# A change to a kernel

A Trainium2 kernel in Tile. Each change is traced through the code before it is run; then its result is given, and at the end why.

## The inputs

From the reference program:

~~~python
D_MODEL = 2048
BATCH = 1
SEQ = 256
DEPTH = 1
A_HEADS = 8
A_HEAD_DIM = 128
A_WIDTH = A_HEADS * A_HEAD_DIM
MOBA_BLOCK = 256
MOBA_TOPK = 3
MOBA_Q_CHUNK = 16
REL_BUCKETS = 32
REL_MAX_EXACT = 16
REL_MAX_DIST = 128
B_HEADS = 8
B_KEY_DIM = 128
B_VAL_DIM = 128
B_FWIDTH = B_HEADS * B_KEY_DIM
B_IWIDTH = B_HEADS * B_VAL_DIM
HGRN_CHUNK = 64
D_FF = ((8 * D_MODEL // 3 + 255) // 256) * 256
PLE_DIM = 256
NORM_EPS = 1e-6
IN_SIZES = (A_WIDTH, A_WIDTH, A_WIDTH, B_FWIDTH, B_FWIDTH, B_IWIDTH, B_IWIDTH, D_MODEL, D_MODEL)
IN_WIDTH = sum(IN_SIZES)
kernel_name = "hybrid_moba_hgrn2_gated_block"
_first_inputs = setup_inputs
_narrow_inputs = setup_inputs
_drawn_inputs = setup_inputs
def setup_inputs(seed: int = 0) -> dict:
    key = jax.random.key(seed)
    ks = jax.random.split(key, 16)
    def w(k, shape, fan_in):
        return jax.random.normal(k, shape, jnp.float32) * fan_in ** -0.5
    def gain(k, shape):
        return 1.0 + 0.01 * jax.random.normal(k, shape, jnp.float32)
    return {
        "x": jax.random.normal(ks[0], (BATCH, SEQ, D_MODEL), jnp.float32),
        "p": jax.random.normal(ks[1], (DEPTH, BATCH, SEQ, PLE_DIM), jnp.float32),
        "norm_mix": gain(ks[2], (DEPTH, D_MODEL)),
        "w_in": w(ks[3], (DEPTH, D_MODEL, IN_WIDTH), D_MODEL),
        "hgrn_norm": gain(ks[4], (DEPTH, B_IWIDTH)),
        "w_proj_a": w(ks[5], (DEPTH, A_WIDTH, D_MODEL), A_WIDTH),
        "w_proj_b": w(ks[6], (DEPTH, B_IWIDTH, D_MODEL), B_IWIDTH),
        "w_out": w(ks[7], (DEPTH, D_MODEL, D_MODEL), D_MODEL),
        "norm_ffn": gain(ks[8], (DEPTH, D_MODEL)),
        "w_gate_up": w(ks[9], (DEPTH, D_MODEL, 2 * D_FF), D_MODEL),
        "w_down": w(ks[10], (DEPTH, D_FF, D_MODEL), D_FF),
        "w_ple": w(ks[11], (DEPTH, PLE_DIM, D_MODEL), PLE_DIM),
        "w_ple_gate": w(ks[12], (DEPTH, D_MODEL, D_MODEL), D_MODEL),
        "rel_bias": 0.1 * jax.random.normal(ks[13], (REL_BUCKETS, A_HEADS), jnp.float32),
        "hgrn_lb_logits": 0.1 * jax.random.normal(ks[14], (DEPTH + 1, B_FWIDTH), jnp.float32),
        "norm_final": gain(ks[15], (D_MODEL,)),
    }
def setup_inputs(seed=0):
    import zlib
    import numpy as np
    out = dict(_first_inputs(seed))
    spreads = {}
    factors = {}
    for name, (base, spread) in spreads.items():
        noise = np.random.default_rng([zlib.crc32(name.encode()), seed]).standard_normal(out[name].shape)
        drawn = base * np.exp(spread * noise) if base else spread * noise
        out[name] = __import__('jax').numpy.asarray(drawn.astype(out[name].dtype))
    for name, factor in factors.items():
        out[name] = (out[name] * factor).astype(out[name].dtype)
    return out
def setup_inputs(seed=0):
    out = dict(_narrow_inputs(seed))
    wider = {'norm_mix': 8.38,
     'hgrn_norm': 12.0,
     'norm_ffn': 9.83,
     'rel_bias': 7.03,
     'norm_final': 6.19}
    for name, times in wider.items():
        mean = out[name].mean()
        out[name] = (mean + times * (out[name] - mean)).astype(out[name].dtype)
    return out
def setup_inputs(seed=0):
    import zlib
    import numpy as np
    out = dict(_drawn_inputs(seed))
    spreads = {}
    factors = {}
    for name, (base, spread) in spreads.items():
        noise = np.random.default_rng([zlib.crc32(name.encode()), seed]).standard_normal(out[name].shape)
        drawn = base * np.exp(spread * noise) if base else spread * noise
        out[name] = __import__('jax').numpy.asarray(drawn.astype(out[name].dtype))
    for name, factor in factors.items():
        out[name] = (out[name] * factor).astype(out[name].dtype)
    return out
~~~

## The kernel

This version passes the check below. Parts that the changes do not touch are left out, as marked.

~~~python
import math
from collections import deque
from contextlib import ExitStack
import numpy as np
import concourse.bass as bass
import concourse.tile as tile
from concourse import mybir
from concourse._compat import with_exitstack
from concourse.masks import make_identity
F32 = mybir.dt.float32
F32R = mybir.dt.float32r
AF = mybir.ActivationFunctionType
OP = mybir.AluOpType
AX = mybir.AxisListType
P = 128
D = 2048
# ... lines 17 to 24 left out
def bucket_onehot():
    n = np.arange(SEQ)[::-1]
    large = EXACT + np.floor(np.log(np.maximum(n, EXACT) / EXACT) / math.log(MAX_DIST / EXACT)
                             * (NBUCKET - EXACT) + 1e-9).astype(np.int64)
    b = np.where(n < EXACT, n, np.minimum(large, NBUCKET - 1))
    return (np.arange(NBUCKET)[:, None] == b[None, :]).astype(np.float32)
@with_exitstack
def hybrid_block_kernel(ctx: ExitStack, tc: tile.TileContext, x, p, norm_mix, w_in, hgrn_norm, w_proj_a,
# ... lines 33 to 39 stand in the diff
    wpool = ctx.enter_context(tc.tile_pool(name="wpool", bufs=1))
    dram = ctx.enter_context(tc.tile_pool(name="dram", bufs=1, space=bass.MemoryType.DRAM))
    pg = ctx.enter_context(tc.tile_pool(name="pg", bufs=4, space=bass.MemoryType.PSUM))
    pt = ctx.enter_context(tc.tile_pool(name="pt", bufs=2, space=bass.MemoryType.PSUM))
    pa = ctx.enter_context(tc.tile_pool(name="pa", bufs=2, space=bass.MemoryType.PSUM))
    ctx.enter_context(tc.manual_schedule())
    def region(i, shape, dtype=F32):
        return regs.tile(shape, dtype, tag=f"r{i}", name=f"r{i}")
# ... lines 48 to 52 left out
        return w.rearrange("a k n -> (a k) n") if len(w.shape) == 3 else w
    w_in, w_proj_a, w_proj_b, w_out, w_gate_up, w_down, w_ple, w_ple_gate = map(
        flat, (w_in, w_proj_a, w_proj_b, w_out, w_gate_up, w_down, w_ple, w_ple_gate))
    xd = x.rearrange("b (h p) d -> p (b h) d", p=P)
    pd = p.rearrange("a b (h p) d -> p (a b h) d", p=P)
    od = out.rearrange("b (h p) d -> p (b h) d", p=P)
    def rows(v):
        if len(v.shape) == 1:
# ... lines 61 to 70 stand in the diff
        t = wpool.tile([P, 2, 512], F32, tag="raw", name="raw", bufs=RAW)
        b["raw"][c] = t
# ... lines 73 to 85 stand in the diff
            return
        b, c = chunks[i]
# ... lines 88 to 125 stand in the diff
        return [stage(s) for s in range(n // 2)]
    def split_x(ps, d, j, g0=None, g1=None):
        if g0 is None:
            nc.scalar.copy(d[:, j:j + 2, 0, :], ps)
            nc.vector.tensor_tensor(out=d[:, j:j + 2, 1, :], in0=ps, in1=d[:, j:j + 2, 0, :].bitcast(F32),
                                    op=OP.subtract)
            return
        for k, g in enumerate((g0, g1)):
            nc.scalar.activation(d[:, j + k, 0, :], ps[:, k, :], AF.Copy, scale=g)
            nc.vector.scalar_tensor_tensor(d[:, j + k, 1, :], ps[:, k, :], g, d[:, j + k, 0, :].bitcast(F32),
                                           op0=OP.mult, op1=OP.subtract)
    def rstd(r, ss, count, n):
        v, t = small(n, "rs_v%d" % n), small(n, "rs_t%d" % n)
        nc.vector.tensor_scalar(v, ss, 1.0 / count, EPS, op0=OP.mult, op1=OP.add)
        nc.scalar.activation(t, v, AF.Sqrt)
        nc.vector.reciprocal(r, t)
        nc.vector.tensor_tensor(out=t, in0=r, in1=r, op=OP.mult)
        nc.vector.tensor_tensor(out=t, in0=t, in1=v, op=OP.mult)
        nc.vector.tensor_scalar(t, t, -0.5, 1.5, op0=OP.mult, op1=OP.add)
        nc.vector.tensor_tensor(out=r, in0=r, in1=t, op=OP.mult)
# ... lines 146 to 164 stand in the diff
    tok = {}
    def dest(key, reg, c):
        def get():
            if key not in tok:
                tok[key] = tok_tile(reg)
# ... lines 170 to 186 stand in the diff
        return (name, lambda kt: (store[kt // 4], kt % 4))
    fh = feats("h", hT)
    names = [("q", 8, 0), ("k", 9, 1024), ("v", 10, 2048), ("qb", 13, 3072), ("ib", 14, 5120),
             ("fb", 11, 4096), ("gb", 12, 6144)]
    for nm, reg, c0 in names:
        for c in range(2):
            d = dest(nm, reg, c)
# ... lines 194 to 215 stand in the diff
    sig = lambda g, c, half: tok["sig", g, c // 2][:, half, (c % 2) * 512:(c % 2) * 512 + 512]
# ... lines 217 to 231 stand in the diff
            tok["x", i] = t = tok_tile(15 + i)
            for half in range(2):
# ... lines 234 to 240 stand in the diff
                hi_q.append(reload_x(c // 2))
        return go
    for c in range(4):
        block(w_proj_a, c * 512, ("ya", lambda kt: (yF[kt // 4], kt % 4)), ev_pa(c))
    for c in range(4):
# ... lines 246 to 259 stand in the diff
                hi_q.append(lambda: norm_r(r2, ss[1]))
        return go
    for c in range(4):
# ... lines 263 to 276 stand in the diff
        block(w_gate_up, j * 512, feats("x2", x2F), ev_g)
        block(w_gate_up, D_FF + j * 512, feats("x2", x2F), ev_u, done)
# ... lines 279 to 285 stand in the diff
                hi_q.append(load_final)
        return go
    def load_p():
        t = regs.tile([P, 2, SEQ], F32, tag="r17", name="p_in")
        nc.gpsimd.dma_start(t, pd)
        hi_q.extend(to_feat("p", 0, lambda k, half: t[:, half, k * P:k * P + P], lambda: pfeat, n=2))
    def load_final():
        tok["gf"] = t = region(8, [P, D])
# ... lines 294 to 320 stand in the diff
        b["nk"] = b["w"].shape[0] // P
        b["raw"], b["hl"] = {}, {}
        chunks.extend((b, c) for c in range(b["nk"] // 2))
    def attention():
        scale = 1.0 / math.sqrt(P)
        S = {}
        def head(h):
            q, k, v = tok["q"], tok["k"], tok["v"]
            hs = slice(h * P, h * P + P)
            def s1():
                ps = pt.tile([P, 2, SEQ], F32, name="tp")
                for i, t in enumerate((q, k)):
                    for half in range(2):
                        nc.tensor.transpose(ps[:, i, half * P:half * P + P], t[:, half, hs], ident)
                S["qk"] = regs.tile([P, 2, SEQ], F32, tag="r17", name="qkT")
                nc.scalar.copy(S["qk"], ps)
            def s2():
                ps = pa.tile([P, 512], F32, name="aux")
# ... lines 339 to 341 left out
                S["s"] = s = regs.tile([P, 384], F32, tag="r18", name="probs")
                m, z = S["mz"][:, 0, :], S["mz"][:, 1, :]
                G = tok["G"][:, h, :]
                cut = (slice(0, 128), slice(128, 384))
                nc.vector.scalar_tensor_tensor(s[:, cut[0]], ps[:, cut[0]], scale, G[:, 128:256],
                                               op0=OP.mult, op1=OP.add)
                nc.vector.scalar_tensor_tensor(s[:, cut[1]], ps[:, cut[1]], scale, G,
                                               op0=OP.mult, op1=OP.add)
# ... lines 350 to 355 left out
                for i in range(2):
                    nc.vector.tensor_scalar(s[:, cut[i]], s[:, cut[i]], z[:, i:i + 1], None, op0=OP.mult)
            def s3():
                ps = pt.tile([P, 2, SEQ], F32, name="tp")
                s = S["s"]
                nc.tensor.transpose(ps[:, 0, 0:P], s[:, 0:128], ident)
                nc.tensor.transpose(ps[:, 0, P:], s[:, 128:256], ident)
                nc.tensor.transpose(ps[:, 1, P:], s[:, 256:384], ident)
                S["pT"] = t = regs.tile([P, 384], F32, tag="r16", name="pT")
                nc.scalar.copy(t[:, 0:256], ps[:, 0, :])
                nc.vector.tensor_copy(t[:, 256:384], ps[:, 1, P:])
            def s4():
                ps = pa.tile([P, 512], F32, name="aux")
# ... lines 369 to 372 left out
                d = lazy(yF, h // 4, 4 + h // 4)()
                nc.scalar.copy(d[:, h % 4, 0, :], ps[:, 0:256])
                nc.vector.tensor_tensor(out=d[:, h % 4, 1, :], in0=ps[:, 0:256],
                                        in1=d[:, h % 4, 0, :].bitcast(F32), op=OP.subtract)
                ready.add(("ya", h))
                if h == HEADS - 1:
                    tok["attn_done"] = True
            return [s1, s2, s3, s4]
        def begin():
            S["mz"] = consts.tile([P, 2, 2], F32, name="mz")
# ... lines 383 to 386 left out
    def hgrn():
        W2 = HEADS * SEQ
        S = {}
# ... lines 390 to 392 left out
        def f_stage(g):
            def go():
                if g == 0:
                    S["F"], S["K"] = big(8), big(10)
                ps = pt.tile([P, 2, SEQ], F32, name="tp")
                for i in range(2):
                    h = 2 * g + i
                    for half in range(2):
                        nc.tensor.transpose(ps[:, i, half * P:half * P + P],
                                            tok["fb"][:, half, h * P:h * P + P], ident)
                for i in range(2):
                    h = 2 * g + i
                    nc.vector.tensor_scalar(S["F"][:, h, :], ps[:, i, :], oml_col(h), lb_col(h),
                                            op0=OP.mult, op1=OP.add)
                hs = slice(2 * g, 2 * g + 2)
                nc.vector.tensor_scalar(S["K"][:, hs, :], S["F"][:, hs, :], -1.0, 1.0,
                                        op0=OP.mult, op1=OP.add)
# ... lines 410 to 412 left out
            def go():
                v = S["F"][:, 4 * g:4 * g + 4, :]
                nc.scalar.activation(v, v, AF.Ln)
            return go
        L += [ln_stage(0), ln_stage(1)]
        def scan_stage(g):
            def go():
                if g == 0:
                    S["m"] = m = region(9, [P, 2 * SEQ])
                    nc.gpsimd.memset(m, 1.0)
                    nc.gpsimd.memset(m.rearrange("p (c t) -> p c t", t=64)[:, :, 0:1], 0.0)
                    S["b"] = big(11)
                hs = slice(2 * g, 2 * g + 2)
                nc.vector.tensor_tensor_scan(fl(S["b"][:, hs, :]), S["m"], fl(S["F"][:, hs, :]), 0.0,
                                             op0=OP.mult, op1=OP.add)
            return go
        L += [scan_stage(g) for g in range(4)]
        def e_stage(g):
            def go():
                if g == 0:
                    S["E"], S["dec"] = big(8), consts.tile([P, HEADS, 4], F32, name="dec")
                hs = slice(4 * g, 4 * g + 4)
                nc.scalar.activation(S["E"][:, hs, :], S["b"][:, hs, :], AF.Exp)
                nc.vector.tensor_copy(S["dec"][:, hs, :],
                                      S["E"][:, hs, :].rearrange("p h (c t) -> p h c t", t=64)[:, :, :, 63])
            return go
        def q_stage(g):
            def go():
                if g == 0:
                    S["q"] = big(9)
                ps = pt.tile([P, 2, SEQ], F32, name="tp")
                for i in range(2):
                    h = 2 * g + i
                    for half in range(2):
                        nc.tensor.transpose(ps[:, i, half * P:half * P + P],
                                            tok["qb"][:, half, h * P:h * P + P], ident)
                hs = slice(2 * g, 2 * g + 2)
                nc.vector.tensor_tensor(out=S["q"][:, hs, :], in0=ps, in1=S["E"][:, hs, :], op=OP.mult)
            return go
        def kd_stage(g):
            def go():
                if g == 0:
                    S["E2"], S["kd"] = big(8), big(13)
                hs = slice(4 * g, 4 * g + 4)
                e = S["E2"][:, hs, :]
                nc.scalar.activation(e, S["b"][:, hs, :], AF.Exp, scale=-1.0)
                nc.vector.tensor_tensor(out=S["kd"][:, hs, :], in0=S["K"][:, hs, :], in1=e, op=OP.mult)
            return go
        def ke_stage(g):
            def go():
                if g == 0:
                    S["E3"] = big(8)
                hs = slice(4 * g, 4 * g + 4)
                e, b, k = S["E3"][:, hs, :], S["b"][:, hs, :], S["K"][:, hs, :]
                c4 = lambda t: t.rearrange("p h (c t) -> p (h c) t", t=64)
                last = c4(b)[:, :, 63:64].to_broadcast([P, 16, 64])
                nc.vector.tensor_tensor(out=c4(e), in0=last, in1=c4(b), op=OP.subtract)
                nc.scalar.activation(e, e, AF.Exp)
                nc.vector.tensor_tensor(out=k, in0=k, in1=e, op=OP.mult)
# ... lines 472 to 474 left out
        def kt_stage(g):
            def go():
                if g == 0:
                    S["ke"] = tok_tile(8)
                half, h0 = divmod(4 * g, 8)
                ps = pt.tile([P, 4, P], F32, name="tp")
                for i in range(4):
                    nc.tensor.transpose(ps[:, i, :], S["K"][:, h0 + i, half * P:half * P + P], ident)
                nc.scalar.copy(S["ke"][:, half, h0 * P:h0 * P + 512], ps.rearrange("p h d -> p (h d)"))
            return go
        L += [kt_stage(g) for g in range(4)]
        def a_stage(h):
            def go():
                if h == 0:
                    S["o"], S["tmp"] = tok_tile(11), region(10, [P, 2, 512])
                    S["aT"] = consts.tile([P, 2, 2, 64], F32, name="aT")
                hs = slice(h * P, h * P + P)
                v = tok["ib"]
                ps = pa.tile([P, 512], F32, name="aux")
                p2 = pt.tile([P, 512], F32, name="tp")
                U = [ps[:, 128:256], p2[:, 0:128], ps[:, 256:384]]
                for c in range(4):
                    half, j = divmod(c, 2)
                    cs = slice(c * 64, c * 64 + 64)
                    rs = slice(j * 64, j * 64 + 64)
                    nc.tensor.matmul(ps[rs, half * 64:half * 64 + 64], lhsT=S["kd"][:, h, cs],
                                     rhs=S["q"][:, h, cs], start=True, stop=True)
                for c in range(3):
                    half, j = divmod(c, 2)
                    rs = slice(j * 64, j * 64 + 64)
                    nc.tensor.matmul(U[c], lhsT=S["ke"][rs, half, hs], rhs=v[rs, half, hs],
                                     start=True, stop=True)
                aT, st = S["aT"][:, h % 2], S["tmp"][:, h % 2]
                nc.vector.tensor_tensor(out=aT, in0=ps[:, 0:128].rearrange("p (c t) -> p c t", t=64),
                                        in1=S["mask"][:, None, :].to_broadcast([P, 2, 64]), op=OP.mult)
                nc.scalar.copy(st[:, 0:P], U[0])
                for c in (1, 2):
                    nc.vector.scalar_tensor_tensor(st[:, c * P:c * P + P], st[:, (c - 1) * P:c * P],
                                                   S["dec"][:, h, c:c + 1], U[c],
                                                   op0=OP.mult, op1=OP.add)
            return go
        def o_stage(h):
            def go():
                hs = slice(h * P, h * P + P)
                v = tok["ib"]
                aT, st = S["aT"][:, h % 2], S["tmp"][:, h % 2]
                ps = pa.tile([P, 512], F32, name="aux")
                for c in range(4):
                    half, j = divmod(c, 2)
                    rs = slice(j * 64, j * 64 + 64)
                    o = ps[rs, half * P:half * P + P]
                    nc.tensor.matmul(o, lhsT=aT[rs, half, :], rhs=v[rs, half, hs], start=True, stop=c == 0)
                    if c:
                        nc.tensor.matmul(o, lhsT=S["q"][:, h, c * 64:c * 64 + 64],
                                         rhs=st[:, (c - 1) * P:c * P], start=False, stop=True)
                nc.scalar.copy(S["o"][:, :, hs], ps[:, 0:256].rearrange("p (a d) -> p a d", a=2))
            return go
        def mask_stage():
            S["mask"] = m = consts.tile([P, 64], F32, name="causal")
# ... lines 534 to 538 left out
        L.append(mask_stage)
        for h in range(HEADS):
            L.append(a_stage(h))
            if h:
                L.append(o_stage(h - 1))
        L.append(o_stage(HEADS - 1))
        def sq_stage(half):
            def go():
                if half == 0:
                    S["sq"] = tok_tile(13)
                    S["ss"] = consts.tile([P, 16], F32, name="hss")
                    S["r"] = consts.tile([P, 16], F32, name="hr")
                nc.scalar.activation(S["sq"][:, half, :], S["o"][:, half, :], AF.Square)
                nc.vector.tensor_reduce(S["ss"][:, 8 * half:8 * half + 8],
                                        S["sq"][:, half, :].rearrange("p (h d) -> p h d", d=P),
                                        axis=AX.X, op=OP.add)
            return go
        def y_stage(g):
            def go():
                for i in range(4):
                    half, h = divmod(4 * g + i, 8)
                    hs = slice(h * P, h * P + P)
                    o = S["o"][:, half, hs]
                    nc.vector.scalar_tensor_tensor(o, o, S["r"][:, 8 * half + h:8 * half + h + 1],
                                                   tok["gb"][:, half, hs], op0=OP.mult, op1=OP.mult)
            return go
        L += [sq_stage(0), sq_stage(1), lambda: rstd(S["r"], S["ss"], P, 16)]
        L += [y_stage(g) for g in range(4)]
        for b in range(2):
# ... lines 568 to 607 stand in the diff
        nc.vector.tensor_tensor(out=m, in0=a, in1=b, op=OP.max)
        nc.vector.tensor_tensor(out=e0, in0=a, in1=m, op=OP.subtract)
        nc.vector.tensor_tensor(out=e1, in0=b, in1=m, op=OP.subtract)
        nc.scalar.activation(lbt[:, 0:2, :], lbt[:, 0:2, :], AF.Exp)
        nc.vector.tensor_tensor(out=m, in0=e0, in1=e1, op=OP.add)
        nc.vector.reciprocal(m, m)
        nc.vector.tensor_tensor(out=e0, in0=e0, in1=m, op=OP.mult)
        nc.vector.tensor_scalar(e1, e0, -1.0, 1.0, op0=OP.mult, op1=OP.add)
    lo_q.append(lb_stage)
    def bias_stage():
        ps = pa.tile([P, 512], F32, name="aux")
        nc.tensor.matmul(ps[0:HEADS, 0:SEQ], lhsT=rb, rhs=oh, start=True, stop=True)
        u = regs.tile([HEADS, 384], F32, tag="r17", name="u")
# ... lines 621 to 625 left out
    def rev_stage():
# ... lines 627 to 630 left out
        T["J"] = j = regs.tile([P, P], F32, tag="r18", name="antidiag")
        nc.gpsimd.memset(j, 0.0)
        nc.gpsimd.affine_select(out=j, in_=j, pattern=[[1, P]], compare_op=OP.not_equal, fill=1.0,
                                base=1 - P, channel_multiplier=1)
        tok["G"] = region(15, [P, HEADS, SEQ])
    def g_stage(i):
        def go():
            ps = pa.tile([P, 512], F32, name="aux")
            hs = slice(2 * i, 2 * i + 2)
            nc.tensor.matmul(ps, lhsT=T["J"], rhs=T["rev"][:, hs, :].rearrange("p h t -> p (h t)"),
# ... lines 641 to 672 stand in the diff
def kernel(**inputs):
    import numpy as _np
    import concourse.bacc as _bacc
    import concourse.tile as _tile
    from concourse import mybir as _mybir
    from concourse.bass_utils import run_bass_kernel_spmd as _run
    nc = _bacc.Bacc("TRN2", target_bir_lowering=False, num_devices=1)
# ... lines 680 to 682 left out
    for name, a in values.items():
        arrays[f"in_{name}_dram"] = a
        args.append(nc.dram_tensor(f"in_{name}_dram", a.shape, _mybir.dt.from_np(a.dtype), kind="ExternalInput").ap())
    for i, (shape, dtype) in enumerate(_OUTS):
        dt = _mybir.dt.from_np(_np.dtype(dtype))
        args.append(nc.dram_tensor(f"out_{i}_dram", shape, dt, kind="ExternalOutput").ap())
# ... lines 689 to 693 left out
~~~

## The check

Each version is built for the chip and then run in the instruction-level simulator with its race detector on. The run must end, and the outputs must be finite and agree with the reference within bounds. A version can fail by a data race, a semaphore race, a deadlock, NaN or inf, wrong values, a read of memory that it has not written, or a refusal by the build. The simulator fills memory that was never written with NaN and refuses most reads of bytes that still belong to an earlier tile. Tile gives a tile its slot at its first write; tiles of one tag take their slots in the order in which the code first writes them, while other ready work may be reordered; a deadlock over slots is found when the kernel is built.

## Change 1, to the kernel above

~~~diff
--- before.py
+++ after.py
@@ -33,7 +33,7 @@
                         w_proj_b, w_out, norm_ffn, w_gate_up, w_down, w_ple, w_ple_gate, rel_bias,
                         lb_logits, norm_final, onehot, out):
     nc = tc.nc
-    RAW, SPL = 5, 3
+    RAW, SPL, WARM = 5, 3, 10
     ahead = SPL - 1
     consts = ctx.enter_context(tc.tile_pool(name="consts", bufs=1))
     regs = ctx.enter_context(tc.tile_pool(name="regs", bufs=1))
@@ -61,10 +61,10 @@
             return v.rearrange("(r c) -> r c", c=P)
         return v.rearrange("a (r c) -> (a r) c", c=P)
     blocks = []
-    def block(w, col, feats, evac, done=None):
-        blocks.append(dict(w=w, col=col, feats=feats, evac=evac, done=done))
+    def block(w, col, feats, evac, done=None, keep=None):
+        blocks.append(dict(w=w, col=col, feats=feats, evac=evac, done=done, keep=keep))
     chunks = []
-    hi_q, lo_q = deque(), deque()
+    pend, hi_q, lo_q = deque(), deque(), deque()
     ready = set()
     def load_w(i):
         b, c = chunks[i]
@@ -73,13 +73,20 @@
         w = b["w"]
         nc.sync.dma_start(t, w[c * 256:(c + 1) * 256, b["col"]:b["col"] + 512].rearrange(
             "(k p) n -> p k n", p=P))
-    def split_w(i):
+    def split_w(i, pieces=1):
         b, c = chunks[i]
         raw = b["raw"].pop(c)
-        hi = wpool.tile([P, 2, 512], F32R, tag="whi", name="whi", bufs=SPL)
-        lo = wpool.tile([P, 2, 512], F32R, tag="wlo", name="wlo", bufs=SPL)
-        nc.scalar.copy(hi, raw)
-        nc.vector.tensor_tensor(out=lo, in0=raw, in1=hi.bitcast(F32), op=OP.subtract)
+        if b["keep"]:
+            hl = regs.tile([P, 2, 2, 512], F32R, tag="r%d" % b["keep"][c], name="wkeep")
+            hi, lo = hl[:, 0], hl[:, 1]
+        else:
+            hi = wpool.tile([P, 2, 512], F32R, tag="whi", name="whi", bufs=SPL)
+            lo = wpool.tile([P, 2, 512], F32R, tag="wlo", name="wlo", bufs=SPL)
+        n = 2 // pieces
+        for k in range(0, 2, n):
+            ks = slice(k, k + n)
+            nc.scalar.copy(hi[:, ks], raw[:, ks])
+            nc.vector.tensor_tensor(out=lo[:, ks], in0=raw[:, ks], in1=hi[:, ks].bitcast(F32), op=OP.subtract)
         b["hl"][c] = (hi, lo)
     def ensure(i):
         if i >= len(chunks):
@@ -88,38 +95,39 @@
         for kt in (2 * c, 2 * c + 1):
             key = b["feats"][0], kt
             while key not in ready:
-                (hi_q if hi_q else lo_q).popleft()()
-    def mm(i):
-        b, c = chunks[i]
-        hi, lo = b["hl"].pop(c)
+                (pend or hi_q or lo_q).popleft()()
+    def mm(b, c, halves, first=None):
+        hi, lo = b["hl"][c]
+        if c == 0:
+            b.setdefault("ps", {}).update({half: pg.tile([P, 512], F32, name="gemm") for half in halves})
         last = 2 * c + 2 == b["nk"]
+        todo = [(half, k, n) for half in halves for k in range(2) for n in range(3)]
         if c == 0:
-            b["ps"] = [pg.tile([P, 512], F32, name="gemm") for _ in range(2)]
-        for half in range(2):
-            for k in range(2):
-                kt = 2 * c + k
-                t, j = b["feats"][1](kt)
-                s = slice(half * P, half * P + P)
-                xh, xl = t[:, j, 0, s], t[:, j, 1, s]
-                for n, (a, m) in enumerate(((xh, hi), (xh, lo), (xl, hi))):
-                    nc.tensor.matmul(b["ps"][half], lhsT=a, rhs=m[:, k, :],
-                                     start=kt == 0 and n == 0, stop=last and k == 1 and n == 2)
+            todo.sort(key=lambda e: (e[1], e[2] == 2, e[0]))
+        begun, left = set(), {half: 6 for half in halves}
+        for half, k, n in todo:
+            t, j = b["feats"][1](2 * c + k)
+            s = slice(half * P, half * P + P)
+            x = t[:, j, n == 1, s]
+            w = (hi, hi, lo)[n][:, k, :]
+            left[half] -= 1
+            nc.tensor.matmul(b["ps"][half], lhsT=x, rhs=w, start=c == 0 and half not in begun,
+                             stop=last and not left[half])
+            begun.add(half)
         if last:
-            for half in range(2):
-                b["evac"](half, b["ps"][half])
-            del b["ps"]
+            b["evac"]([(half, b["ps"].pop(half)) for half in halves])
             if b["done"]:
-                b["done"]()
+                b["done"](halves)
     ident = consts.tile([P, P], F32, name="ident")
     small = lambda n, name: consts.tile([P, n], F32, name=name)
-    def to_feat(name, kt0, src, dst, gain=None, n=4):
+    def to_feat(name, kt0, src, dst, gain=None, n=4, j0=0):
         def stage(s):
             def go():
                 ps = pt.tile([P, 2, SEQ], F32, name="tp")
                 for k in range(2):
                     for half in range(2):
                         nc.tensor.transpose(ps[:, k, half * P:half * P + P], src(2 * s + k, half), ident)
-                split_x(ps, dst(), 2 * s, gain and gain(2 * s), gain and gain(2 * s + 1))
+                split_x(ps, dst(), j0 + 2 * s, gain and gain(2 * s), gain and gain(2 * s + 1))
                 ready.add((name, kt0 + 2 * s))
                 ready.add((name, kt0 + 2 * s + 1))
             return go
@@ -146,19 +154,19 @@
     junk = consts.tile([P, 512], F32, name="junk")
     def sumsq(src, acc):
         nc.scalar.activation(junk, src, AF.Square, accum_out=acc)
-    def norm_r(r, ssb):
-        s = small(2, "ss2")
+    def norm_r(r, ssb, n=2):
+        s = small(n, "ss_%d" % n)
         nc.vector.tensor_reduce(s, ssb, axis=AX.X, op=OP.add)
-        rstd(r, s, D, 2)
-    ss = [consts.tile([P, 2, 4], F32, name=f"ss_{i}") for i in range(3)]
+        rstd(r, s, D, n)
+    ss = [consts.tile([P, 2, 4], F32, name=f"ssq_{i}") for i in range(3)]
     r1, r2, r3 = (small(2, f"r_{i}") for i in range(3))
     T = {}
-    vrow = consts.tile([56, P], F32, name="vrow")
-    vec = consts.tile([P, 56], F32, name="vec")
+    vrow = consts.tile([40, P], F32, name="vrow")
+    vec = consts.tile([P, 40], F32, name="vec")
     lbt = consts.tile([P, 4, 8], F32, name="lbt")
     pfeat = consts.tile([P, 2, 2, SEQ], F32R, name="pfeat")
     rb = consts.tile([NBUCKET, HEADS], F32, name="rb")
-    G_MIX, G_FFN, G_HGRN, LB = 0, 16, 32, 40
+    G_FFN, G_HGRN, LB = 0, 16, 24
     col = lambda base, j: vec[:, base + j:base + j + 1]
     lb_col = lambda h: lbt[:, 0, h:h + 1]
     oml_col = lambda h: lbt[:, 1, h:h + 1]
@@ -170,17 +178,19 @@
             return tok[key]
         return lambda half: get()[:, half, c * 512:c * 512 + 512]
     def evac_scaled(d):
-        def go(half, ps):
+        def go(pss):
             while "r1" not in tok:
-                hi_q.popleft()()
-            if half == 0:
-                nc.scalar.activation(d(half), ps, AF.Copy, scale=r1[:, 0:1])
-            else:
-                nc.vector.tensor_scalar(d(half), ps, r1[:, 1:2], None, op0=OP.mult)
+                (pend or hi_q).popleft()()
+            for half, ps in pss:
+                if half == 0:
+                    nc.scalar.activation(d(half), ps, AF.Copy, scale=r1[:, 0:1])
+                else:
+                    nc.vector.tensor_scalar(d(half), ps, r1[:, 1:2], None, op0=OP.mult)
         return go
     def evac_act(d, fn):
-        def go(half, ps):
-            nc.scalar.activation(d(half), ps, fn, scale=r1[:, half:half + 1])
+        def go(pss):
+            for half, ps in pss:
+                nc.scalar.activation(d(half), ps, fn, scale=r1[:, half:half + 1])
         return go
     hT = {}
     def feats(name, store):
@@ -194,22 +204,21 @@
             fn = {"fb": AF.Sigmoid, "gb": AF.Silu}.get(nm)
             done = None
             if nm == "v" and c == 1:
-                done = lambda: lo_q.extend(attention())
+                done = lambda halves: lo_q.extend(attention())
             if nm == "gb" and c == 1:
-                done = lambda: lo_q.extend(hgrn())
+                done = lambda halves: lo_q.extend(hgrn())
             block(w_in, c0 + c * 512, fh, evac_act(d, fn) if fn else evac_scaled(d), done)
     def before_gates():
-        while lo_q and not tok.get("attn_done"):
-            lo_q.popleft()()
+        while not tok.get("attn_done"):
+            (pend or lo_q).popleft()()
     for g, base in ((0, 7168), (1, 9216)):
         for c in range(4):
             d = dest(("sig", g, c // 2), 15 + 2 * g + c // 2, c % 2)
             ev = evac_act(d, AF.Sigmoid)
             if g == 0 and c == 0:
-                def ev0(half, ps, ev=ev):
-                    if half == 0:
-                        before_gates()
-                    ev(half, ps)
+                def ev0(pss, ev=ev):
+                    before_gates()
+                    ev(pss)
                 block(w_in, base, fh, ev0)
             else:
                 block(w_in, base + c * 512, fh, ev)
@@ -217,15 +226,17 @@
     yF, mF, x2F, x3F, aF = {}, {}, {}, {}, {}
     lazy = lambda store, b, reg: (lambda: store[b] if b in store else store.setdefault(b, feat_tile(reg)))
     def ev_pa(c):
-        def go(half, ps):
-            s = sig(0, c, half)
-            nc.vector.tensor_tensor(out=s, in0=ps, in1=s, op=OP.mult)
+        def go(pss):
+            for half, ps in pss:
+                s = sig(0, c, half)
+                nc.vector.tensor_tensor(out=s, in0=ps, in1=s, op=OP.mult)
         return go
     def ev_pb(c):
-        def go(half, ps):
-            s, a = sig(1, c, half), sig(0, c, half)
-            nc.vector.tensor_tensor(out=s, in0=ps, in1=s, op=OP.mult)
-            nc.vector.tensor_tensor(out=a, in0=a, in1=s, op=OP.add)
+        def go(pss):
+            for half, ps in pss:
+                s, a = sig(1, c, half), sig(0, c, half)
+                nc.vector.tensor_tensor(out=s, in0=ps, in1=s, op=OP.mult)
+                nc.vector.tensor_tensor(out=a, in0=a, in1=s, op=OP.add)
         return go
     def reload_x(i):
         def go():
@@ -234,7 +245,7 @@
                 nc.gpsimd.dma_start(t[:, half, :], xd[:, half, i * 1024:(i + 1) * 1024])
         return go
     def mixed(c):
-        def go():
+        def go(halves):
             hi_q.extend(to_feat("mix", 4 * c, lambda k, half: sig(0, c, half)[:, k * P:k * P + P],
                                 lazy(mF, c, c)))
             if c % 2:
@@ -246,14 +257,15 @@
         block(w_proj_b, c * 512, ("yb", lambda kt: (yF[2 + kt // 4], kt % 4)), ev_pb(c), mixed(c))
     xs = lambda c, half: tok["x", c // 2][:, half, (c % 2) * 512:(c % 2) * 512 + 512]
     def residual(c, acc=None):
-        def go(half, ps):
-            s = xs(c, half)
-            nc.vector.tensor_tensor(out=s, in0=ps, in1=s, op=OP.add)
-            if acc is not None:
-                sumsq(s, acc[:, half, c:c + 1])
+        def go(pss):
+            for half, ps in pss:
+                s = xs(c, half)
+                nc.vector.tensor_tensor(out=s, in0=ps, in1=s, op=OP.add)
+                if acc is not None:
+                    sumsq(s, acc[:, half, c:c + 1])
         return go
     def after_out(c):
-        def go():
+        def go(halves):
             hi_q.extend(to_feat("x2", 4 * c, lambda k, half: xs(c, half)[:, k * P:k * P + P],
                                 lazy(x2F, c, 4 + c), gain=lambda k: col(G_FFN, 4 * c + k)))
             if c == 3:
@@ -263,14 +275,15 @@
         block(w_out, c * 512, feats("mix", mF), residual(c, ss[1]), after_out(c))
     def ffn(j):
         st = {}
-        def ev_g(half, ps):
-            if half == 0:
-                st["s"] = regs.tile([P, 2, 512], F32, tag="r%d" % (17 + j % 2), name="ffn_s")
-            nc.scalar.activation(st["s"][:, half, :], ps, AF.Silu, scale=r2[:, half:half + 1])
-        def ev_u(half, ps):
-            s = st["s"][:, half, :]
-            nc.vector.scalar_tensor_tensor(s, ps, r2[:, half:half + 1], s, op0=OP.mult, op1=OP.mult)
-        def done():
+        def ev_g(pss):
+            st["s"] = regs.tile([P, 2, 512], F32, tag="r%d" % (17 + j % 2), name="ffn_s")
+            for half, ps in pss:
+                nc.scalar.activation(st["s"][:, half, :], ps, AF.Silu, scale=r2[:, half:half + 1])
+        def ev_u(pss):
+            for half, ps in pss:
+                s = st["s"][:, half, :]
+                nc.vector.scalar_tensor_tensor(s, ps, r2[:, half:half + 1], s, op0=OP.mult, op1=OP.mult)
+        def done(halves):
             reg = 8 + j if j < 7 else j - 7
             hi_q.extend(to_feat("act", 4 * j, lambda k, half: st["s"][:, half, k * P:k * P + P],
                                 lazy(aF, j, reg)))
@@ -279,7 +292,7 @@
     for j in range(D_FF // 512):
         ffn(j)
     def after_down(c):
-        def go():
+        def go(halves):
             hi_q.extend(to_feat("x3", 4 * c, lambda k, half: xs(c, half)[:, k * P:k * P + P],
                                 lazy(x3F, c, 4 + c)))
             if c == 3:
@@ -294,27 +307,67 @@
         nc.gpsimd.dma_start(t, bass.AP(tensor=norm_final.tensor, offset=norm_final.offset,
                                        ap=[[0, P], [1, D]]))
     for c in range(4):
-        def dn(c=c):
+        def dn(halves, c=c):
             if c == 0:
                 hi_q.append(load_p)
-            after_down(c)()
+            after_down(c)(halves)
         block(w_down, c * 512, feats("act", aF), residual(c), dn)
     def final(c):
         st = {}
-        def ev_p(half, ps):
+        cs = slice(c * 512, c * 512 + 512)
+        def ev_p(pss):
+            t = regs.tile([P, 2, 2, 512], F32, tag=("r9", "r10", "r17", "r18")[c], name="ple")
+            st["u"], st["g"] = t[:, 0], t[:, 1]
+            for half, ps in pss:
+                nc.scalar.copy(st["u"][:, half, :], ps)
+        def ev_g(pss):
+            for half, ps in pss:
+                nc.scalar.activation(st["g"][:, half, :], ps, AF.Sigmoid)
+            for half, ps in pss:
+                g, u, s = st["g"][:, half, :], st["u"][:, half, :], xs(c, half)
+                nc.vector.tensor_tensor(out=g, in0=g, in1=u, op=OP.mult)
+                nc.vector.tensor_tensor(out=s, in0=s, in1=g, op=OP.add)
+                sumsq(s, ss[2][:, half, c:c + 1])
+        def gain(half):
+            def go():
+                s = xs(c, half)
+                nc.vector.tensor_tensor(out=s, in0=s, in1=tok["gf"][:, cs], op=OP.mult)
+            return go
+        def scaled(half):
+            def go():
+                r = r3[:, half:half + 1]
+                s = xs(c, half)
+                if c == 3:
+                    nc.vector.scalar_tensor_tensor(s, s, r, tok["gf"][:, cs], op0=OP.mult, op1=OP.mult)
+                elif c == 2:
+                    nc.vector.tensor_scalar(s, s, r, None, op0=OP.mult)
+                else:
+                    nc.scalar.activation(s, s, AF.Copy, scale=r)
+                nc.sync.dma_start(od[:, half, cs], s)
+            return go
+        def done(halves):
+            if c < 3:
+                tail.extend(gain(half) for half in range(2))
+                tails.append(scaled)
+                return
+            half = halves[0]
+            nc.scalar.activation(rs_warm, rs_warm, AF.Sqrt)
+            rows_r = [lambda: norm_r(r3[:, half:half + 1], ss[2][:, half:half + 1, :], 1)]
+            todo = rows_r + [scaled(half)] + [f(half) for f in tails]
             if half == 0:
-                st["u"] = regs.tile([P, 2, 512], F32, tag="r%d" % (9 + c % 2), name="ple_u")
-                st["g"] = regs.tile([P, 2, 512], F32, tag="r%d" % (11 + c % 2), name="ple_g")
-            nc.scalar.copy(st["u"][:, half, :], ps)
-        def ev_g(half, ps):
-            g, u, s = st["g"][:, half, :], st["u"][:, half, :], xs(c, half)
-            nc.scalar.activation(g, ps, AF.Sigmoid)
-            nc.vector.tensor_tensor(out=g, in0=g, in1=u, op=OP.mult)
-            nc.vector.tensor_tensor(out=s, in0=s, in1=g, op=OP.add)
-            sumsq(s, ss[2][:, half, c:c + 1])
-            nc.vector.tensor_tensor(out=s, in0=s, in1=tok["gf"][:, c * 512:c * 512 + 512], op=OP.mult)
+                hi_q.extend(tail)
+                hi_q.extend(todo)
+            else:
+                while hi_q:
+                    hi_q.popleft()()
+                for f in todo:
+                    f()
         block(w_ple, c * 512, ("p", lambda kt: (pfeat, kt)), ev_p)
-        block(w_ple_gate, c * 512, feats("x3", x3F), ev_g)
+        block(w_ple_gate, c * 512, feats("x3", x3F), ev_g, done,
+              keep=(0, 1, 2, 3, 11, 12, 13, 14) if c == 3 else None)
+    tail, tails = [], []
+    rs_warm = small(1, "rs_warm")
+    nc.gpsimd.memset(rs_warm, 1.0)
     for c in range(4):
         final(c)
     for b in blocks:
@@ -568,40 +621,50 @@
             L += to_feat("yb", 4 * b, lambda k, half, b=b: S["o"][:, half, (4 * b + k) * P:(4 * b + k) * P + P],
                          lazy(yF, 2 + b, 6 + b), gain=lambda k, b=b: col(G_HGRN, 4 * b + k))
         return L
+    zero = consts.tile([P, 512], mybir.dt.bfloat16, name="zero")
+    nc.vector.memset(zero, 0.0)
+    mixrow = consts.tile([16, P], F32, name="mixrow")
+    mixcol = consts.tile([P, 16], F32, name="mixcol")
+    nc.scalar.dma_start(mixrow, rows(norm_mix))
     for i in range(2):
         tok["x0", i] = tok_tile(15 + i)
-    x0 = lambda c, half: tok["x0", c // 2][:, half, (c % 2) * 512:(c % 2) * 512 + 512]
-    def load_x(c):
-        for half in range(2):
-            nc.sync.dma_start(x0(c, half), xd[:, half, c * 512:c * 512 + 512])
-    load_x(0)
-    nc.gpsimd.dma_start(vrow[0:16, :], rows(norm_mix))
-    load_w(0)
-    load_w(1)
-    load_x(1)
+    x0 = lambda c, half: tok["x0", c // 4][:, half, (c % 4) * 256:(c % 4) * 256 + 256]
+    for c in range(8):
+        nc.sync.dma_start(tok["x0", c // 4][:, :, (c % 4) * 256:(c % 4) * 256 + 256],
+                          xd[:, :, c * 256:c * 256 + 256])
+        if c < RAW:
+            load_w(c)
     make_identity(nc, ident)
-    nc.gpsimd.dma_start(vrow[16:32, :], rows(norm_ffn))
-    nc.gpsimd.dma_start(vrow[32:40, :], rows(hgrn_norm))
-    nc.gpsimd.dma_start(vrow[40:56, :], rows(lb_logits))
-    load_w(2)
-    load_w(3)
-    load_x(2)
-    load_w(4)
-    load_x(3)
+    nc.gpsimd.dma_start(vrow[0:16, :], rows(norm_ffn))
+    nc.gpsimd.dma_start(vrow[16:24, :], rows(hgrn_norm))
+    nc.gpsimd.dma_start(vrow[24:40, :], rows(lb_logits))
     nc.gpsimd.dma_start(rb, rel_bias)
     oh = regs.tile([NBUCKET, SEQ], F32, tag="r18", name="onehot")
     nc.gpsimd.dma_start(oh, onehot)
+    nc.scalar.activation(junk[:, 0:8], zero[:, 0:8], AF.Square)
+    warm = pa.tile([P, 512], F32, name="aux")
+    for i in range(WARM):
+        nc.tensor.matmul(warm, lhsT=zero[:, 0:P], rhs=zero, start=True, stop=True)
     ps = pa.tile([P, 512], F32, name="aux")
-    nc.tensor.transpose(ps[:, 0:56], vrow, ident[0:56, 0:56])
-    nc.vector.tensor_copy(vec, ps[:, 0:56])
-    for c in range(4):
-        hi_q.extend(to_feat("h", 4 * c, lambda k, half, c=c: x0(c, half)[:, k * P:k * P + P],
-                            lazy(hT, c, c), gain=lambda k, c=c: col(G_MIX, 4 * c + k)))
-        def sq(c=c):
+    nc.tensor.transpose(ps[:, 0:16], mixrow, ident[0:16, 0:16])
+    nc.vector.tensor_copy(mixcol, ps[:, 0:16])
+    def vec_stage():
+        ps = pa.tile([P, 512], F32, name="aux")
+        nc.tensor.transpose(ps[:, 0:40], vrow, ident[0:40, 0:40])
+        nc.vector.tensor_copy(vec, ps[:, 0:40])
+    nop = lambda: None
+    for c in range(8):
+        hi_q.extend(to_feat("h", 2 * c, lambda k, half, c=c: x0(c, half)[:, k * P:k * P + P],
+                            lazy(hT, c // 2, c // 2), n=2, j0=2 * (c % 2),
+                            gain=lambda k, c=c: mixcol[:, 2 * c + k:2 * c + k + 1]))
+    def sq(c):
+        def go():
             for half in range(2):
-                sumsq(x0(c, half), ss[0][:, half, c:c + 1])
-        hi_q.append(sq)
+                sumsq(tok["x0", c // 2][:, half, (c % 2) * 512:(c % 2) * 512 + 512], ss[0][:, half, c:c + 1])
+        return go
+    hi_q.extend(sq(c) for c in range(4))
     hi_q.append(lambda: (norm_r(r1, ss[0]), tok.update(r1=True)))
+    lo_q.append(vec_stage)
     def lb_stage():
         a, b = vec[:, LB:LB + 8], vec[:, LB + 8:LB + 16]
         m, e0, e1 = lbt[:, 3, :], lbt[:, 0, :], lbt[:, 1, :]
@@ -641,32 +704,30 @@
                              start=True, stop=True)
             nc.vector.tensor_copy(tok["G"][:, hs, :].rearrange("p h t -> p (h t)"), ps)
         return go
-    lo_q.extend([bias_stage, rev_stage] + [g_stage(i) for i in range(4)])
-    loaded = 5
+    lo_q.extend([bias_stage] + [nop] * 4 + [rev_stage] + [nop] * 5 + [g_stage(i) for i in range(4)])
+    loaded = RAW
     for i in range(ahead):
         ensure(i)
-        split_w(i)
+        split_w(i, 2 if i == 0 else 1)
     for i in range(len(chunks)):
+        b, c = chunks[i]
         if i + ahead < len(chunks):
             split_w(i + ahead)
         while loaded < len(chunks) and loaded <= i + ahead + RAW:
             load_w(loaded)
             loaded += 1
         ensure(i + 1)
-        mm(i)
-        if hi_q:
-            hi_q.popleft()()
-        elif lo_q:
-            lo_q.popleft()()
-    norm_r(r3, ss[2])
-    for half in range(2):
-        for i in range(2):
-            t = tok["x", i][:, half, :]
-            if i == 0:
-                nc.scalar.activation(t, t, AF.Copy, scale=r3[:, half:half + 1])
-            else:
-                nc.vector.tensor_scalar(t, t, r3[:, half:half + 1], None, op0=OP.mult)
-            nc.sync.dma_start(od[:, half, i * 1024:(i + 1) * 1024], t)
+        q = hi_q or lo_q
+        if q:
+            pend.append(q.popleft())
+        mm(b, c, (0,) if b["keep"] else (0, 1))
+        if pend:
+            pend.popleft()()
+    for c in range(b["nk"] // 2):
+        for _ in range(1 if c < 4 else 3):
+            if hi_q:
+                hi_q.popleft()()
+        mm(b, c, (1,))
 _INS = ['x', 'p', 'norm_mix', 'w_in', 'hgrn_norm', 'w_proj_a', 'w_proj_b', 'w_out', 'norm_ffn', 'w_gate_up',
         'w_down', 'w_ple', 'w_ple_gate', 'rel_bias', 'hgrn_lb_logits', 'norm_final']
 _OUTS = [((1, 256, 2048), 'float32')]
~~~

### Trace

1. The diff in order.
   - `WARM` is added.
   - `block` gains `keep`, and the `pend` queue is added.
   - `split_w` gains pieces and `wkeep` tiles in `regs`.
   - `mm` takes halves, reorders its matmuls and evacuates lists.
   - `to_feat` gains `j0`.
   - `norm_r` gains n, and the `ss_i` tiles become `ssq_i`.
   - `vrow`/`vec` shrink from 56 to 40.
   - Evacuations take lists; `before_gates` drains `pend`.
   - `final` uses `ple` tiles in r9, r10, r17, r18, and gains tail tasks.
   - The start loads x in 8 pieces and adds `zero`, `mixrow`, `mixcol`, warm matmuls and `vec_stage`.
   - The loop uses `pend`, then a second pass for half 1.

2. Do the products in `mm` stay right? `x = t[:, j, n == 1, s]` with `(hi, hi, lo)[n]` gives xh·hi, xl·hi, xh·lo, the same three as before. The bool index acts as 0 or 1. At c=0 the sort gives k0: half 0 n0,n1; half 1 n0,n1; half 0 n2; half 1 n2; then k1. Each half has its own [128,512] fp32 `gemm` tile, which is one whole 2 KiB bank. The Trainium skill's PSUM page says a start clears the written bits of the bank it writes, so two interleaved groups in two banks do not disturb each other. `begun` gives one start per half, and `left` reaches 0 at the sixth product, giving one stop. For `w_ple`, nk=2, so c=0 is also the last and both flags fall in one call. This closes.

3. Startup data. `xd[:, :, c*256:...]` goes to `tok["x0", c // 4]`; c=5 fills columns 256 to 511 of r16. Its stage reads `x0(5, half)`, the same bytes, writes `hT[2]` at j=2,3 (`j0=2*(5%2)`), uses `mixcol` 10 and 11, and marks h10 and h11. `feats` reads kt=10 as `store[2]`, index 2. For c=7 the result is `hT[3]`, j 2,3, kt 14,15. `mixcol` is written by the copy before any h stage is called; `mixrow` has 16 rows of 128, matching norm_mix.

4. `vec`: norm_ffn fills rows 0–15, hgrn_norm 16–23, lb_logits (2·1024/128 = 16 rows) 24–39. `LB = 24` and `G_HGRN = 16` agree. `vec_stage` precedes `lb_stage` in `lo_q`, and no h stage reads `vec` any more. Closed by FIFO order.

5. Queue trips. `hi_q` starts with 8 h stages, 4 sq, 1 norm. The two leading `ensure` calls run h0 and h1. Trips 0 to 5 put h2 to h7 in `pend` and run them after `mm`; trip 6 runs sq0. At trip 7 `pend` holds sq1; the evacuation of the first q block loops `(pend or hi_q).popleft()()` through sq1, sq2, sq3 and the norm, so r1 is written before its read. Trips 8 to 24 run vec, lb, bias, four nops, rev, five nops and four g stages. `tok["G"]` takes r15 only after x0's last read in trip 7. Attention enters `lo_q` at trip 47, after G is complete. `pend` holds at most one task, always the oldest, so order is kept.

6. Could r2 be read before it is written? The done of w_out c=3 queues two x2 stages and `norm_r(r2, ...)`. The next trips take them one each, ahead of chunk 7 of ffn 0, where `ev_g` first reads r2. Closed by three tasks against eight trips.

7. Does `wkeep` overwrite live data? Tags r0–r3 and r11–r14 last hold `aF`: j=3..6 in r11–r14, j=7..10 in r0–r3 (D_FF is 5632, 11 blocks). Their readers are the w_down matmuls, all issued before gate 0. The last block's first split comes two chunks ahead, deep in gate 2. `ple` takes r9 and r10 (aF j=1,2, dead), r17 (p_in, read by the p stage before ple 0) and r18 (ffn_s j=9, dead). gf is in r8, x3F in r4–r7, x in r15–r16. No overlap.

8. The final passes. The loop runs half 0 of gate 3 with `(0,)`; at c=7 `done((0,))` queues 6 gains, the norm, c=3's scaling and three scalings: 11 tasks. The second loop pops 1 for c<4 and 3 after, at most 16. At its c=7, `done((1,))` first drains `hi_q`, then runs its own five. `sumsq` for c<3 runs in `ev_g`, before the `gain` multiplies, so the norm sees ungained values. c=3 gets gf in its `scaled`. Every half and column group is multiplied once by gf and once by r3, then stored once. Half 0's r3 column is separate from half 1's. The kept hi/lo remain in `b["hl"]`.

9. Name collisions: `ss_2` is now the norm scratch, and the former `ss_2` is `ssq_2`, so the tags differ. `warm` uses name `aux`; passing code already gives `p2` and `ps` one name `tp` in a two-slot pool, with 4+2+2 banks filling all 8, so names set tags and no bank is added. `warm` has no reader and its slot frees after the tenth matmul.

10. Space. regs: 19·8192 = 155648; raw 20480; whi and wlo 24576; total 200704. Consts at 32-byte rounding: pfeat 4096, junk 2048, zero 1024, aT 1024, ident 512, vrow 512, mixrow 512, causal 256, vec 160, lbt 128, dec 128, others about 800; near 11200. Sum about 211904 against about 208 KiB (by the Trainium skill's SBUF page). About 1 KiB remains; left-out lines could hold another small tile, but none shows.

11. New operands. The bf16 `zero` matmul writes fp32 PSUM; the VectorE memset is of SBUF; `rs_warm` is set by gpsimd before its Sqrt. The first `junk` write reads 8 written columns of `zero`. `mixrow` goes through the scalar queue without a cast. All are legal.

12. Slots: three whi/wlo hold chunks i, i+1, i+2, and raw holds chunks 3–7 after trip 0. The output stores on sync follow all weight loads. No cycle forms.

13. Riskiest is `wkeep` over the `aF` regions, closed by w_down's matmuls being issued earlier and by slot release. Next is the tight space. No fault follows; a pass is expected.

Verdict before the run: it passes the check (chance of passing: 88 in 100).

### Result

The version passed the check.

## Why change 1 passed

A near version read memory that it had not written, or went out of bounds:

~~~text
RuntimeError: Attempt to read data for sbuf tensor ssq_0_79 (id: 8) accessed memory that's partially uninitialized
~~~

From that version to this one:

~~~diff
--- before.py
+++ after.py
@@ -65,5 +65,5 @@
         blocks.append(dict(w=w, col=col, feats=feats, evac=evac, done=done, keep=keep))
     chunks = []
-    hi_q, lo_q = deque(), deque()
+    pend, hi_q, lo_q = deque(), deque(), deque()
     ready = set()
     def load_w(i):
@@ -96,5 +96,5 @@
             key = b["feats"][0], kt
             while key not in ready:
-                (hi_q if hi_q else lo_q).popleft()()
+                (pend or hi_q or lo_q).popleft()()
     def mm(b, c, halves, first=None):
         hi, lo = b["hl"][c]
@@ -181,5 +181,5 @@
         def go(pss):
             while "r1" not in tok:
-                hi_q.popleft()()
+                (pend or hi_q).popleft()()
             for half, ps in pss:
                 if half == 0:
@@ -210,6 +210,6 @@
             block(w_in, c0 + c * 512, fh, evac_act(d, fn) if fn else evac_scaled(d), done)
     def before_gates():
-        while lo_q and not tok.get("attn_done"):
-            lo_q.popleft()()
+        while not tok.get("attn_done"):
+            (pend or lo_q).popleft()()
     for g, base in ((0, 7168), (1, 9216)):
         for c in range(4):
@@ -719,7 +719,9 @@
         ensure(i + 1)
         q = hi_q or lo_q
-        task = q.popleft() if q else nop
+        if q:
+            pend.append(q.popleft())
         mm(b, c, (0,) if b["keep"] else (0, 1))
-        task()
+        if pend:
+            pend.popleft()()
     for c in range(b["nk"] // 2):
         for _ in range(1 if c < 4 else 3):
~~~

The place where it could most easily have broken is the first evacuation, at trip 7. The two leading `ensure` calls run h0 and h1, trips 0 to 5 run h2 to h7, and trip 6 runs sq0. At trip 7 sq1 leaves `hi_q` before `mm`. That `mm` is the last chunk of the first q block, so `evac_scaled` runs tasks until `"r1"` is in `tok`.

Here sq1 goes to `pend`, and `(pend or hi_q).popleft()()` takes it first, then sq2, sq3 and the norm. All four columns of `ss[0]` are therefore written before `norm_r(r1, ss[0])` is issued.

In the near version `task = q.popleft() if q else nop` held sq1 in a local, and `hi_q.popleft()()` could not reach it. The norm was issued with column 1 of both halves unwritten. The message names `ssq_0`, "partially uninitialized", which fits. It does not name the reading instruction, but the only printed instruction that takes `ss[0]` as an input is `norm_r`'s `tensor_reduce`.

The rule comes from the code: Tile orders conflicting accesses to a tile as they are written, so a task taken out of its queue must still be issued before a later task that reads its result. What that version would compute on a chip is not run.

The trace in hindsight. Step 5 decided it: it walked trips 0 to 7 and had the evacuation loop "through sq1, sq2, sq3 and the norm, so r1 is written before its read". The near version lacks exactly that sq1. Recounted: 8 + 4 + 1 tasks in `hi_q`; 6 + 5 = 11 tail tasks against 4 + 12 = 16 pops; 200704 bytes of regions and weights; raw chunks 3 to 7 after trip 0. Step 10 rested on an estimate, "others about 800", and on left-out lines; the pass settles that the build finds room. It also settles the doubts about `wkeep` over `aF`, in the simulator, and about slot cycles, when the kernel is built. Step 13 called `wkeep` the riskiest access, while the queue order was where the near version broke.

To carry over. When a change takes a task out of its queue before a call that may itself drain that queue, check that the drain can still reach the held task, by running the first trip at which the drain happens.
